# A change to a kernel

A Trainium2 kernel in raw Bass. Each change is traced through the code before it is run; then its result is given, and at the end why.

## The inputs

From the reference program:

~~~python
D_MODEL = 1024
BATCH = 1
SEQ = 256
DEPTH = 2
DEC_BATCH = 8
DEC_SEQ = 4
PAST_LEN = 2048
PAGE_SIZE = 128
D_MIX = D_MODEL
GROUP_W = D_MIX // 4
H_A = 4
HD_A = GROUP_W // H_A
CONV_W = 4
LRU_C = 8.0
H_B = 4
DK_B = GROUP_W // H_B
DV_B = GROUP_W // H_B
H_C = 4
DK_C = GROUP_W // H_C
DV_C = GROUP_W // H_C
H_D = 4
DK_D = GROUP_W // H_D
DV_D = GROUP_W // H_D
CHUNK = 64
ROPE_BASE = 10000.0
D_FF = 2816
N_EXPERTS = 8
TOP_K = 2
D_FF_EXPERT = 1408
N_DENSE = (DEPTH + 1) // 2
N_MOE = DEPTH // 2
ALPHA = (2.0 * DEPTH) ** 0.25
BETA = (8.0 * DEPTH) ** -0.25
LN_EPS = 1e-5
HEAD_EPS = 1e-6
NEG_BIG = -1e30
LB_FLOOR = 1e-30
PROJ_SIZES = (GROUP_W, GROUP_W,
              H_B * DK_B, H_B * DK_B, H_B * DV_B, H_B * DV_B, H_B, H_B,
              H_C * DK_C, H_C * DK_C, H_C * DV_C, H_C * DV_C,
              H_D * DK_D, H_D * DK_D, H_D * DV_D, H_D * DV_D)
D_IN = sum(PROJ_SIZES)
kernel_name = 'hybrid_rglru_mlstm_retnet_hgrn2_decode_step'
~~~

The reference program's inputs, by name, type and shape:

~~~text
x_prompt: float32 [1, 256, 1024]
x_sample: float32 [8, 4, 1024]
state_rglru_h: float32 [2, 8, 256]
state_rglru_conv: float32 [2, 8, 3, 256]
state_mlstm_C: float32 [2, 8, 4, 64, 64]
state_mlstm_n: float32 [2, 8, 4, 64]
state_mlstm_m: float32 [2, 8, 4]
state_ret_S: float32 [2, 8, 4, 64, 64]
state_hgrn_S: float32 [2, 8, 4, 64, 64]
w_in: float32 [2, 1024, 3592]
w_out: float32 [2, 1024, 1024]
ln_mix_g: float32 [2, 1024]
ln_mix_b: float32 [2, 1024]
ln_ffn_g: float32 [2, 1024]
ln_ffn_b: float32 [2, 1024]
conv_w: float32 [2, 4, 256]
conv_b: float32 [2, 256]
lru_wr: float32 [2, 4, 64, 64]
lru_br: float32 [2, 256]
lru_wi: float32 [2, 4, 64, 64]
lru_bi: float32 [2, 256]
lru_lambda: float32 [2, 256]
mlstm_bi: float32 [2, 4]
mlstm_bf: float32 [2, 4]
mlstm_norm_g: float32 [2, 256]
ret_norm_g: float32 [2, 256]
hgrn_lb: float32 [2, 256]
hgrn_norm_g: float32 [2, 256]
ffn_w1: float32 [1, 1024, 2816]
ffn_w3: float32 [1, 1024, 2816]
ffn_w2: float32 [1, 2816, 1024]
moe_router: float32 [1, 1024, 8]
moe_router_b: float32 [1, 8]
moe_w1: float32 [1, 8, 1024, 1408]
moe_w3: float32 [1, 8, 1024, 1408]
moe_w2: float32 [1, 8, 1408, 1024]
~~~

## The kernel

This version passes the check below. Parts that the changes do not touch are left out, as marked.

~~~python
from contextlib import ExitStack
import numpy as np
import concourse.bass as bass
from concourse import mybir
F32 = mybir.dt.float32
U32 = mybir.dt.uint32
ALU = mybir.AluOpType
ACT = mybir.ActivationFunctionType
AX_X = mybir.AxisListType.X
P = 128
D, KT = 1024, 8
SEQ, NB, DSEQ = 256, 8, 4
NS = NB * DSEQ
T = SEQ + NS
DEPTH, GW, NH, HD = 2, 256, 4, 64
# ... lines 16 to 18 left out
NPT = 28
XA, GA, QB, KB, VB, OB, QC, KC, VC, GC, QD, FD, ID, GD = range(0, NPT, 2)
ALPHA = (2.0 * DEPTH) ** 0.25
# ... lines 22 to 29 left out
NEG = -1e30
ORDER = (FD, QD, KB, QB, XA, VB, KC, QC, ID, VC, GA, GD, GC, OB)
SEVEN = (4, 5, 6, 7, 9, 10, 11, 12)
N_SEVEN = len(SEVEN)
DENSE = tuple(panel for panel in range(len(ORDER)) if panel not in SEVEN)
DENSE_SLOT = {0: 0, 1: 1, 2: 0, 3: 1, 8: 2, 13: 0}
SEVEN_BUF = (0, 1, 0, 1, 1, 0, 1, 0)
# ... lines 37 to 42 stand in the diff
TOKEN_HALVES = slice(0, TH), slice(TH, T)
LN_HALVES = TOKEN_HALVES, HALVES, HALVES[::-1]
ROWS_ORDER = (1, 0, 2)
NUP, KH, KD = 11, KT // 2, 11
HALF_OUT, HALF_DOWN = 6, 5
NCH = 4
CH, CO = D_FE // NCH, D // NCH
# ... lines 50 to 58 left out
for _name, _rows in (("ln_mix_g", 16), ("ln_mix_b", 16), ("ln_ffn_g", 16), ("ln_ffn_b", 16), ("conv_w", 16),
# ... lines 60 to 64 left out
for _name, _n in (("vectors", NVEC), ("state_cols", 160), ("gate_bias", 2 * DEPTH), ("m0", DEPTH * NB),
# ... lines 66 to 70 left out
in_ps in_ev sx_in_0 sx_in_1 sx_t sx_w sx_pe sx_ac sx_dv swap_k_in swap_q_in out_ps out_x up_ps ffn_h down_ps down_x x_ready mixed vm_ready states_stored
w_sums dw_sums x_sums h_sums ffn_pe ffn_dv ffn_ac
gate_ps gate_dv gate_ac lru_ps lru_dv lru_ac hg_ps hg_dv hg_ac ret_ps ret_dv ret_ac ml_ps ml_dv ml_ac
# ... lines 74 to 79 left out
""".split()
STEPS = {
# ... lines 82 to 90 left out
    "hg_ac": "kexp qtanh ln z0 z1 z2 z3 z4 z5 z6 ends vt sq sd",
    "ret_ps": "s01 s23 keys vt out pstate states mean var rb",
    "ret_dv": "rot_k rot_q qs w01 w23 keys y pstate states ctr rr n",
    "ret_ac": "vt sq sd",
# ... lines 95 to 114 left out
def shape_tables():
    parts, where, at = [], {}, 0
    def put(name, a):
        nonlocal at
        a = np.asarray(a, np.float32)
        full = np.zeros((P,) + a.shape[1:], np.float32)
# ... lines 121 to 177 left out
def decoder_kernel(nc, A, out, tab, where):
    with ExitStack() as ctx:
        def sb(name, shape):
            return ctx.enter_context(nc.sbuf_tensor(name, shape, F32))
        S = {n: ctx.enter_context(nc.semaphore(n)) for n in SEMAPHORES}
        def mark(name, step, l):
            return S[name], len(STEPS[name]) * l + STEPS[name].index(step) + 1
        def dense(i):
            return 2 * DENSE.index(i // 2) + i % 2
        def seven_group(name, l, q, g):
            return S[name], 3 * (N_SEVEN * l + q) + g + 1
        def seven_sum(l, q, i):
# ... lines 190 to 195 stand in the diff
                return seven_out(l, SEVEN.index(panel), 1)
            return S["in_ev"], N_IN * l + dense(2 * panel + tile % 2) + 1
        def ffn(name, step, n):
            return S[name], FFN[name].index((step, n)) + 1
        ffn_issued = {name: 0 for name in FFN}
        def ffn_done(ins, name, step, n):
# ... lines 202 to 205 left out
        def done(ins, name, step, l):
            issued[name] += 1
            assert issued[name] == mark(name, step, l)[1], (name, step, l)
            ins.then_inc(S[name], 1)
        loaded = {}
        full = [ctx.enter_context(nc.semaphore(f"slot_full_{i}")) for i in range(11)]
# ... lines 212 to 216 left out
        OV = sb("overlay", [P, 11264])
        TB = sb("tables", [P, tab.shape[1]])
        X = sb("x", [P, KT, T])[:, :, :]
# ... lines 220 to 225 left out
        SM = sb("small", [P, 600])
        LC = sb("layer_consts", [P, 16])
        PS = ctx.enter_context(nc.psum_tensor("ps", [P, 8, 512], F32))
# ... lines 229 to 235 left out
        def cut(buf, at, *shape):
            a = buf[:, at:at + int(np.prod(shape))]
            if len(shape) == 2:
                a = a.rearrange("p (a b) -> p a b", a=shape[0])
            if len(shape) == 3:
                a = a.rearrange("p (a b c) -> p a b c", a=shape[0], b=shape[1])
            if len(shape) == 4:
                a = a.rearrange("p (a b c d) -> p a b c d", a=shape[0], b=shape[1], c=shape[2])
            return a
        VE, STC, GB, M0, RW, RB = (CO_[:, at:at + n] for at, n in COLS.values())
        GB = GB.rearrange("p (k l) -> p k l", k=2)
        M0 = M0.rearrange("p (l b) -> p l b", l=DEPTH)
# ... lines 248 to 250 left out
        proj = cut(OV, 0, NPT, T)
        mixed = cut(OV, NPT * T, KT, T)
# ... lines 253 to 266 left out
        UPF = UP[:, :, :].rearrange("p a b -> p (a b)")
# ... lines 268 to 272 left out
        W2ALL = cut(OV, 0, FT, D)
# ... lines 274 to 282 left out
        GLO, GHI = cut(OV, 0, 3, D), cut(OV, 3 * D, 3, D)
        LNROWS, LNLAST = cut(MB, 5696, 2, D), cut(MB, 5696 + 2 * D, 2, CO)
        ZLAST = OV[:, 8 * D + 2 * CO:8 * D + 3 * CO]
# ... lines 286 to 296 left out
        def slot(s):
            return UP[:, s, :].rearrange("p (k n) -> p k n", k=8)
        TU = cut(OV, NPT * T, 4, KH, TH)
        UPSUM = [[cut(UPF, 8 * 2048 + 3072 * h + 1024 * i, 2, KH, P) for i in range(3)] for h in range(2)]
        UPB = [UP[:, s:s + 2, :].rearrange("p j (k n) -> p j k n", n=256) for s, _ in UP_SLOTS]
        S1B = [cut(UPF, 5 * 2048 + 2 * TH * i, 2, TH) for i in range(2)]
        S5B = cut(UPF, 5 * 2048 + 4 * TH, 2, TH)
        CB = cut(UPF, 5 * 2048 + 6 * TH, 2, 3, TH)
        TD = [cut(MB, 0, KD, TH), cut(MB, KD * TH, KD, TH), None, cut(MB, 6924, KD, TH)]
        T3D = [cut(MB, 2 * KD * TH, 2, TH), cut(MB, 2 * KD * TH + 2 * TH, 2, TH)]
        T3D += [cut(OV, (NPT + KT) * T + 2 * TH * i, 2, TH) for i in range(3)] + [cut(OV, 22 * T + 3 * TH, 1, TH)]
# ... lines 308 to 313 stand in the diff
        def panels(name):
            return [[A[name][l, i] for i in range(A[name].shape[1])] for l in range(A[name].shape[0])]
        w_in, w_out, f_w1, f_w3, f_w2 = (panels(n) for n in ("w_in", "w_out", "ffn_w1", "ffn_w3", "ffn_w2"))
        PFIN = sb("prompt_states", [P, 3, 2, HD])
        QH = sb("sample_queries", [P, 2, 2, NS])
        GE = sb("end_decay", [P, 2, 1 + NB])
        SC0 = sb("chunk_state", [P, 2, HD])
# ... lines 321 to 323 left out
        rb, rm = SM[:, 0:T], SM[:, T:2 * T]
        gsb = cut(scr, 5562 + 3 * 576, 1, T)[:, 0]
        mcol = SM[:, 2 * T:2 * T + 24].rearrange("p (t k h) -> p t k h", t=3, k=2)
# ... lines 327 to 331 left out
        QN, IS = proj[:, GD, 0:2 * NS].rearrange("p (w t) -> p w t", w=2), sb("inter_scale", [P, 2, NS])[:, :, :]
        k_hg, q_hg, b_hg = proj[:, FD:FD + 2], mixed[:, 6:8], proj[:, GA:GA + 2]
        ATALL = mixed[:, 2:6].rearrange("p k t -> p (k t)")
        AT = ATALL[:, 0:2 * NH * P].rearrange("p (c h i) -> p c h i", c=2, h=NH)
        ATs = ATALL[0:NS, 2 * NH * P:2 * NH * P + NH * NS].rearrange("p (h i) -> p h i", h=NH)
        Y_ML, Y_RET, Y_HG = (proj[:, tile:tile + 2] for tile in (KB, KC, QD))
# ... lines 338 to 341 left out
        SD_HG, RR_HG = ROWS[:, 2 * T:3 * T], SM[:, 0:T]
        SD_RET, RR_RET = ROWS[:, 0:T], SM[:, T:2 * T]
        NL = len(LEVELS) + 1
        LG, SEL, PB, GTOK = (SM[:, 24 * i:24 * i + 24].rearrange("p (t e) -> p t e", t=3) for i in range(4))
        TOP = SM[:, 96:120].rearrange("p (t e) -> p t e", t=3)
        EQ = SM[:, 120:168].rearrange("p (n t e) -> p n t e", n=2, t=3)
        PICK = SM[:, 168:216].rearrange("p (n t e) -> p n t e", n=2, t=3)
        CHOICE, ROW = (SM[:, at:at + 6].rearrange("p (n t) -> p n t", n=2) for at in (216, 222))
        E2, G1, G2, FIRST, GDIF, GLOW, GHIGH = (SM[:, 228 + 3 * i:231 + 3 * i] for i in range(7))
        ZSUM, ZMEAN, ZSQ, ZSD, HIGH, GEARLY, HLAST = (SM[:, 249 + 3 * i:252 + 3 * i] for i in range(7))
# ... lines 352 to 371 left out
        def _(sp):
            def x_half_in(i):
                k = slice(4 * i, 4 * i + 4)
                sp.dma_start(X[:, k], A["x"].rearrange("p (k t) -> p k t", k=KT)[:, k]).then_inc(S[f"x_in_{i}"], 16)
            def refill(s, key, src, nk=KT):
                loaded[key] = loaded.get(("n", s), 0) + 16
                loaded["n", s] = loaded[key]
                sp.dma_start(UP[:, s, 0:nk * 256], src).then_inc(full[s], 16)
# ... lines 380 to 383 left out
            for l in range(DEPTH):
                if l:
                    sp.wait_ge(*mark("gate_ps", "gates", l - 1))
# ... lines 387 to 398 left out
                for i in range(4):
                    if i >= 2:
                        sp.wait_ge(S["in_ps"], N_IN * l + 2 * i - 2)
                    if l == 0 and i == 0:
# ... lines 403 to 405 left out
                        sp.dma_start(UP[:, 0, 1024:2048], w_in[0][0][:, 1024:2048]).then_inc(full[0], 16)
# ... lines 407 to 417 left out
                sp.wait_ge(S["in_ps"], N_IN * l + 8)
                seven_in(1)
                sp.wait_ge(*seven_group("sx_pe", l, 0, 2))
                seven_in(2)
                sp.wait_ge(*seven_group("sx_pe", l, 1, 2))
                seven_in(3)
                sp.wait_ge(*seven_group("sx_pe", l, 2, 2))
                dense_in(8)
                sp.wait_ge(*seven_group("sx_pe", l, 3, 2))
                seven_in(4)
                sp.wait_ge(*mark("ml_ps", "states", l))
                refill(5, ("out", l, 3), w_out[l][3])
                sp.wait_ge(S["in_ps"], N_IN * l + dense(2 * 8 + 1) + 1)
                seven_in(5)
                sp.wait_ge(*seven_group("sx_pe", l, 4, 2))
                seven_in(6)
                sp.wait_ge(*seven_group("sx_pe", l, 5, 2))
                seven_in(7)
                sp.wait_ge(*seven_group("sx_pe", l, 6, 2))
                dense_in(13)
                sp.wait_ge(*seven_group("sx_pe", l, 7, 2))
                for u in range(3):
                    refill(2 + u, ("out", l, u), w_out[l][u])
                sp.wait_ge(*seven_out(l, N_SEVEN - 1, 1))
                if l == 0:
                    refill(1, ("up", 0, 1), f_w3[0][0])
                    sp.wait_ge(S["in_ps"], N_IN)
                    refill(0, ("up", 0, 0), f_w1[0][0])
                if l == 0:
                    for n in range(1, NUP):
                        if n == 1:
                            sp.wait_ge(*mark("mixed", "B", 0))
                        elif n == 2:
                            sp.wait_ge(S["out_ps"], 2)
# ... lines 452 to 493 left out
            sp.wait_ge(S["in_ps"], 2 * N_IN)
            first_pair(W1_PAIR, w1_full, w1, 0)
            sp.wait_ge(*mark("mixed", "B", 1))
            for i in range(1, 4):
                first_pair(W1_PAIR, w1_full, w1, i)
            sp.wait_ge(S["out_ps"], HALF_OUT + 1)
            first_pair(W3_PAIR, w3_full, w3, 0)
            sp.wait_ge(S["out_ps"], HALF_OUT + 2)
            first_pair(W3_PAIR, w3_full, w3, 1)
            first_down_part(1)
            sp.wait_ge(S["out_ps"], HALF_OUT + 5)
            first_pair(W3_PAIR, w3_full, w3, 2)
            sp.wait_ge(S["out_ps"], HALF_OUT + 6)
            first_pair(W3_PAIR, w3_full, w3, 3)
            first_down_part(3)
            sp.wait_ge(S["x_ready"], 6 * KT)
# ... lines 510 to 532 left out
        def _(pool):
            def weight_sum(n, i):
                w, (s1, s2, s4) = UPB[n], UPSUM[n % 2]
                a11, a12, a21, a22 = (w[:, :, k:k + KH, b:b + P] for b in (0, P) for k in (0, KH))
                if i == 0:
                    for j, s in enumerate(UP_SLOTS[n]):
                        pool.wait_ge(full[s], loaded["up", n, j])
                    pool.tensor_tensor(s1, a21, a22, ALU.add).then_inc(S["w_sums"], 1)
                if i == 1:
                    pool.wait_ge(S["w_sums"], 4 * n + 1)
                    pool.tensor_tensor(s2, s1, a11, ALU.subtract).then_inc(S["w_sums"], 1)
                if i == 2:
                    pool.tensor_tensor(a21, a11, a21, ALU.subtract).then_inc(S["w_sums"], 1)
                if i == 3:
                    pool.wait_ge(S["w_sums"], 4 * n + 2)
                    pool.tensor_tensor(s4, a12, s2, ALU.subtract).then_inc(S["w_sums"], 1)
            pool.dma_start(CO_[:, :], A["columns"]).then_inc(S["columns_in"], 16)
            pool.memset(scr[:, 5562:7866], 0.0).then_inc(S["levels_zeroed"], 1)
            for l in range(DEPTH):
# ... lines 552 to 560 left out
                if l:
                    pool.wait_ge(S["out_ps"], 1)
# ... lines 563 to 569 left out
                pool.wait_ge(*mark("ml_ac", "vt", l))
# ... lines 571 to 574 left out
                pool.wait_ge(*mark("lru_dv", "out", l))
                pool.wait_ge(*mark("hg_ac", "vt", l))
                values(VM_HG, 2)
                pool.wait_ge(*mark("ret_ac", "vt", l))
                pool.wait_ge(*mark("ml_dv", "rr", l))
# ... lines 580 to 585 left out
                pool.wait_ge(*mark("ml_dv", "states", l))
                store_states(0)
                store(out["mlstm_m"][l], M1[0:P:HR, :])
                pool.wait_ge(*mark("hg_dv", "states", l))
                store_states(2)
                pool.wait_ge(*mark("lru_dv", "out", l))
                store(out["columns"][l], OUTC[:, 0:90])
                pool.wait_ge(*mark("ret_dv", "states", l))
# ... lines 594 to 630 left out
            pool.wait_ge(S["states_stored"], 16 * DEPTH * STORES)
        @block.tensor
        def _(pe):
            def mm(o, lhsT, rhs, start=True, stop=True):
                return pe.matmul(o, lhsT, rhs, start=start, stop=stop)
# ... lines 636 to 640 left out
            def mean(q, h, evicted, count):
# ... lines 642 to 648 left out
                mm(PS[:, 6, c], tb("lnmean"), X[:, 7, c], False, True).then_inc(S["ln_mean_ps"], 1)
# ... lines 650 to 657 left out
            def tile_out(bank, w, nk, rhs, k0=0, kend=None, c=slice(0, T)):
                kend = nk if kend is None else kend
                for k in range(nk):
                    last = mm(PS[:, bank, c], w(k), rhs[:, k0 + k, c], k0 + k == 0, k0 + k == kend - 1)
                return last
            def x_half(q, h, k):
                pe.wait_ge(S["x_ready"], 2 * KT * q + KT * h + k + 1)
            def mix(l):
                A_, B_, C_ = 2, 4, 6
                def need(name, step):
                    pe.wait_ge(*mark(name, step, l))
                def end(ins, name, step):
                    done(ins, name, step, l)
                def tile_ready(i):
                    panel, bank = i // 2, i % 2
                    if bank == 0:
                        pe.wait_ge(full[DENSE_SLOT[panel]], loaded["in", l, panel])
# ... lines 675 to 677 left out
                    elif panel:
                        pe.wait_ge(S["in_ev"], N_IN * l + dense(i - 2) + 1)
                    return DENSE_SLOT[panel]
                def proj_tile(i, *cols):
# ... lines 682 to 685 left out
                    if cols[-1].stop == T:
                        last.then_inc(S["in_ps"], 1)
                def tile_piece(i, k0, k1):
# ... lines 689 to 691 left out
                    if k1 == KT:
                        last.then_inc(S["in_ps"], 1)
                def seven(q, start, end):
# ... lines 695 to 698 left out
                    for j in range(start, end):
# ... lines 700 to 702 left out
                        if j == 0:
                            pe.wait_ge(S[f"sx_in_{SEVEN_BUF[q]}"], loaded["seven", l, q])
                        if at == 0:
# ... lines 706 to 709 left out
                            else:
                                pe.wait_ge(S["in_ev"], N_IN * l + dense(2 * SEVEN[q] - 2 + bank) + 1)
                        if j == 2:
                            pe.wait_ge(S["sx_t"], 4 * l + 4)
                        if j == 3:
                            pe.wait_ge(*seven_sum(l, q, 0))
                        if j == 4:
                            pe.wait_ge(*seven_sum(l, q, 1))
                        if j == 5:
                            pe.wait_ge(*seven_sum(l, q, 2))
                        if j == 6:
                            pe.wait_ge(*seven_sum(l, q, 3))
# ... lines 722 to 724 left out
                        if j + 1 == SEVEN_GROUPS[g][1]:
                            last.then_inc(S["sx_pe"], 1)
# ... lines 727 to 882 left out
                def level_sample(bank):
                    for p in range(2):
                        for h in range(2):
                            r = slice(HD * h, HD * h + HD)
# ... lines 887 to 902 left out
                if l == 0:
# ... lines 904 to 908 left out
                    for h, sem in enumerate((S["first_panel_in"], full[0])):
                        ks = range(4 * h, 4 * h + 4)
                        pe.wait_ge(S[f"x_in_{h}"], 16)
                        for k in ks:
                            j = HR * (k % NH)
                            last = mm(PS[j:j + HR, A_, 0:T], WG[:, k, :], X[:, k], k < NH, k >= NH)
# ... lines 915 to 917 left out
                        for b in range(2):
# ... lines 919 to 921 left out
                            for k in ks:
                                last = mm(PS[:, b, 0:T], slot(0)[:, k, b * P:b * P + P], X[:, k], k == 0, k == KT - 1)
                            if h:
                                last.then_inc(S["in_ps"], 1)
                else:
                    first, second = HALVES
                    gates(first)
                    mean(1, 1, S["down_x"], HALF_DOWN)
                    proj_tile(0, first)
                    proj_tile(1, first)
# ... lines 932 to 943 stand in the diff
                need("gate_dv", "lif")
                pe.wait_ge(S["tables_in"], 16)
                level(1, B_)
                gate_cols()
                seven(0, 0, 3)
                gate_heads()
                need("gate_dv", "mcol")
# ... lines 951 to 971 left out
                keys(C_, proj[:, KB:KB + 2], "ml_ps")
# ... lines 973 to 1046 left out
                for p in range(2):
# ... lines 1048 to 1052 left out
                    for h in range(2):
                        r = slice(HD * h, HD * h + HD)
# ... lines 1055 to 1061 left out
                need("ret_ac", "vt")
# ... lines 1063 to 1086 left out
                need("ret_ac", "sq")
                head_var(B_, SQ_RET, "ret_ps")
                need("hg_dv", "rr")
                head_scale(C_, RR_HG, "hg_ps")
                proj_tile(26)
                need("ret_dv", "rr")
                head_scale(A_, RR_RET, "ret_ps")
# ... lines 1094 to 1100 stand in the diff
                    for n, k in enumerate((0, 1, 6, 7, 4, 5, 2, 3)):
                        last = mm(PS[:, bank + b, c], slot(2 + u)[:, k, b * P:b * P + P], mixed[:, k, c], n == 0, n == KT - 1)
                    if b:
                        last.then_inc(S["out_ps"], 1)
                pe.wait_ge(full[2], loaded["out", l, 0])
                for part in ((0, 1, 6, 7, 4, 5), (2, 3)):
                    for b in range(2):
# ... lines 1108 to 1121 stand in the diff
                mean(2 * l, 0, out[0], out[1] + 4)
                out_tile(2, 1, second, 4)
                out_tile(3, 0, second, 2)
                variance(2 * l, 0)
                out_tile(3, 1, second, 2)
                if l == 0:
                    def quarter(n, j, k0, b):
                        return UPB[n][:, j, k0:k0 + KH, b * P:b * P + P]
                    def product(bank, w, x, opens):
                        for k in range(KH):
                            last = pe.matmul(PS[:, bank, 0:TH], w[:, k], x(k), start=opens and k == 0, stop=k == KH - 1,
                                             skip_group_check=not opens)
                        return last
                    def up_p1(n):
                        for j in range(2):
                            pe.wait_ge(full[UP_SLOTS[n][j]], loaded["up", n, j])
                            if n >= 2:
                                pe.wait_ge(*ffn("ffn_dv", "h11", n - 2))
                            def x11(k):
                                if n == 0 and j == 0:
                                    x_half(0, 0, k)
                                return X[:, k, first]
                            last = product(2 * (n % 2) + j, quarter(n, j, 0, 0), x11, True)
                            if n == 0 and j == 0:
                                mean(0, 1, out[0], out[1] + HALF_OUT)
                        ffn_done(last, "ffn_pe", "p1", n)
                    def up_p2(n):
                        pe.wait_ge(*ffn("ffn_ac", "s1", n))
                        for j in range(2):
                            def x21(k):
                                if n == 0 and j == 0:
                                    x_half(0, 0, KH + k)
                                return X[:, KH + k, first]
                            last = product(2 * (n % 2) + j, quarter(n, j, KH, 0), x21, False)
                            if n == 0 and j == 0:
                                variance(0, 1)
# ... lines 1158 to 1172 stand in the diff
                            last = product(4 + j, UPSUM[n % 2][1][:, j], lambda k: TU[:, 1, k], True)
# ... lines 1174 to 1180 stand in the diff
                        ffn_done(last, "ffn_pe", "p7", n)
                    def up_p3(n):
                        pe.wait_ge(S["w_sums"], 4 * n + 4)
                        pe.wait_ge(S["x_ready"], 2 * KT)
                        pe.wait_ge(*ffn("ffn_ac", "s5", n))
                        for j in range(2):
# ... lines 1187 to 1193 stand in the diff
                        last.then_inc(S["up_ps"], 1)
                    up_p1(0)
                    up_p1(1)
                    up_p2(0)
                    up_p2(1)
                    up_p5(0)
                    up_p6(0)
# ... lines 1201 to 1225 left out
                    def long_product(bank, w, x, opens):
                        for k in range(KD):
                            last = pe.matmul(PS[:, bank, 0:TH], w[:, k], x(k), start=opens and k == 0, stop=k == KD - 1,
                                             skip_group_check=not opens)
# ... lines 1230 to 1241 left out
                    for m, (a, b, c) in enumerate(((2, 0, 3), (1, 5, 4), (2, 0, 3))):
                        w = WD[m % 2]
                        for j, s in enumerate(DOWN_SLOTS[m % 2]):
                            pe.wait_ge(full[s], loaded["down", m, j])
# ... lines 1246 to 1268 left out
                    def down_part(b, j, c, bank):
                        s = DOWN_SLOTS[1][j]
                        pe.wait_ge(full[s], loaded["down", 3, j])
# ... lines 1272 to 1545 left out
        def _(act):
            def f(o, i, fn, **kw):
                return act.activation(o, i, fn, **kw)
# ... lines 1549 to 1554 left out
            def squares(q, h):
                for i in range(2):
                    act.wait_ge(S["ln_xc"], 4 * q + 2 * h + i + 1)
                    c = LN_HALVES[q][h]
                    f(SQS[q][:, 4 * i:4 * i + 4, c], X[:, 4 * i:4 * i + 4, c], ACT.Square).then_inc(S["ln_sq"], 1)
# ... lines 1560 to 1563 left out
            def shift_tiles(q, l, h, b, tiles):
                c = LN_HALVES[q][h]
                for k in tiles:
                    act.wait_ge(S["ln_xn"], 2 * KT * q + KT * h + k + 1)
                    f(X[:, k, c], X[:, k, c], ACT.Identity, bias=vec[b][:, KT * l + k:KT * l + k + 1]
                      ).then_inc(S["x_ready"], 1)
            def shifts(q, l, h, b):
                deviation(q, h)
                shift_tiles(q, l, h, b, range(KT))
            def mix(l):
                def need(name, step):
                    act.wait_ge(*mark(name, step, l))
                def end(ins, name, step):
                    done(ins, name, step, l)
# ... lines 1578 to 1584 stand in the diff
                        act.wait_ge(*seven_out(l, q - 1, min(g, 1)))
                    n = SEVEN_GROUPS[g][1] - SEVEN_GROUPS[g][0]
                    f(SEVEN_OUT[g], PS[:, (3 * q + g) % 2, 0:n * TH].rearrange("p (n t) -> p n t", n=n), ACT.Copy
                      ).then_inc(S["sx_ac"], 1)
                def level(e):
                    need("hg_dv", f"x{e}")
                    left, right = level_view(XB[e % 2], LEVELS[e])
# ... lines 1592 to 1601 left out
                def values(bank, kind, name):
# ... lines 1603 to 1605 left out
                    f(dst, PS[:, bank, :].rearrange("p (t h v) -> p t h v", t=2, h=NH), ACT.Copy)
                    f(values_of(kind, slice(0, NS), 2), PS[0:NS, bank + 1, 0:256].rearrange("p (h v) -> p h v", h=NH), ACT.Copy)
                    end(f(SAMPLE_VALUES[kind], PS[:, bank + 1, 256:256 + HD], ACT.Copy), name, "vt")
                def head_dev(bank, sd, name):
                    need(name.replace("_ac", "_ps"), "var")
                    end(f(sd, PS[:, bank, 0:T], ACT.Sqrt, bias=HEAD_EPS), name, "sd")
# ... lines 1612 to 1620 left out
                end(f(q_hg, proj[:, QD:QD + 2], ACT.Tanh, scale=0.5), "hg_ac", "qtanh")
# ... lines 1622 to 1725 left out
            def up_s1(n):
                act.wait_ge(*ffn("ffn_pe", "p1", n))
# ... lines 1728 to 1730 left out
            def x_rows(t):
                n = P if t < 2 else NS
                for i in range(2):
                    act.wait_ge(S["xtk_ps"], 2 * ROWS_ORDER.index(t) + i + 1)
                    f(XTK[0:n, t, 512 * i:512 * i + 512], PS[0:n, 2 + 2 * t + i, :], ACT.Copy
                      ).then_inc(S["xtk_done"], 1)
            for l in range(DEPTH):
# ... lines 1738 to 1746 left out
                else:
# ... lines 1748 to 1752 left out
                    act.wait_ge(S["states_stored"], 16 * STORES * DEPTH)
                    x_rows(1)
                    shift_tiles(2, 1, 1, "ln_mix_b", range(KT))
                if l == 0:
                    def up_s5(n):
                        act.wait_ge(*ffn("ffn_pe", "p5", n))
# ... lines 1759 to 1761 left out
                    def up_g11(n):
                        act.wait_ge(*ffn("ffn_pe", "p2", n))
# ... lines 1764 to 1806 left out
            with act.If(sparse):
# ... lines 1808 to 1811 left out
                def rows_out(e):
# ... lines 1813 to 1815 left out
                    for g in range(NG):
                        f(YB[:, g], PS[:, (0 if e == NE - 2 else 3 * ((e + 1) % 2)) + g, 0:CO], ACT.Copy).then_inc(S["y_ev"], 1)
# ... lines 1818 to 1826 left out
                for part in range(2):
                    act.wait_ge(S["dl_step"], part + 1)
                    f(YLAST[part], PS[:, part, 0:(2 - part) * CO], ACT.Copy).then_inc(S["y_last"], 1)
# ... lines 1830 to 1841 left out
        def _(v):
            chain = [0]
            def link(ins):
                chain[0] += 1
                ins.then_inc(S["dve_chain"], 1)
                v.wait_ge(S["dve_chain"], chain[0])
            def sig(ins, s, n):
                ins.then_inc(s, 1)
                v.wait_ge(s, n)
            tt, ts, stt, cp = v.tensor_tensor, v.tensor_scalar, v.scalar_tensor_tensor, v.tensor_copy
            M, AD, SU, MX, MN = ALU.mult, ALU.add, ALU.subtract, ALU.max, ALU.min
# ... lines 1853 to 1864 left out
            s2 = N0S[:, 26:28]
# ... lines 1866 to 1893 left out
            def residual(m, c, bank, evicted):
                x2 = X[:, 2 * m:2 * m + 2, c]
                stt(x2, x2, ALPHA, PS[:, bank:bank + 2, c], M, AD).then_inc(evicted, 1)
            def tile_sum(m, c, done_by):
                v.wait_ge(*done_by)
                if m == 0:
                    link(tt(XS[:, c], X[:, 0, c], X[:, 1, c], AD))
                else:
                    link(tt(XS[:, c], XS[:, c], X[:, 2 * m, c], AD))
                    last = tt(XS[:, c], XS[:, c], X[:, 2 * m + 1, c], AD)
                    if m == 2:
                        last.then_inc(S["x_sum"], 1)
                    else:
                        link(last)
            def center(q, h):
# ... lines 1909 to 1911 left out
                for i in range(2):
                    x4 = X[:, 4 * i:4 * i + 4, c]
                    tt(x4, x4, PS[:, 6, c].unsqueeze(1).to_broadcast([P, 4, n]), SU).then_inc(S["ln_xc"], 1)
# ... lines 1915 to 1924 left out
            def scale_tiles(q, l, h, g, tiles):
                c = LN_HALVES[q][h]
                for k in tiles:
                    stt(X[:, k, c], X[:, k, c], vec[g][:, KT * l + k:KT * l + k + 1], RSTD[:, c], M, M
                        ).then_inc(S["ln_xn"], 1)
# ... lines 1930 to 1932 left out
            def mix(l):
                def need(name, step):
                    v.wait_ge(*mark(name, step, l))
# ... lines 1936 to 1968 left out
                def gate_cols():
# ... lines 1970 to 1972 left out
                    end_wait(cp(mcol[:, 2, 1, 0:1], PS[:, 6, 20:21]), "gate_dv", "mcol")
# ... lines 1974 to 2185 left out
                def token_sums():
                    if l:
                        v.wait_ge(S["x_ready"], 4 * KT)
# ... lines 2189 to 2192 left out
                    b11, b12, b21, b22 = (X[:, k:k + KH, c] for k in (0, KH) for c in TOKEN_HALVES)
                    sig(tt(TX[:, 0], b11, b12, SU), S["sx_t"], 4 * l + 1)
                    sig(tt(TX[:, 1], b22, TX[:, 0], AD), S["sx_t"], 4 * l + 2)
                    tt(TX[:, 2], b12, b22, SU).then_inc(S["sx_t"], 1)
                    tt(TX[:, 3], TX[:, 1], b21, SU).then_inc(S["sx_t"], 1)
                def panel_sums(q, steps=(0, 1, 2, 3)):
                    w11, w12, w22, w21, s2, s4, s1 = BLOCKS[SEVEN_BUF[q]]
                    if 0 in steps:
                        v.wait_ge(S[f"sx_in_{SEVEN_BUF[q]}"], loaded["seven", l, q])
                        tt(s1, w21, w22, AD).then_inc(S["sx_w"], 1)
                        v.wait_ge(*seven_sum(l, q, 0))
                    if 1 in steps:
                        tt(s2, s1, w11, AD).then_inc(S["sx_w"], 1)
                    if 2 in steps:
                        tt(w21, w21, w11, AD).then_inc(S["sx_w"], 1)
                    if 3 in steps:
                        v.wait_ge(*seven_sum(l, q, 1))
                        tt(s4, s2, w12, AD).then_inc(S["sx_w"], 1)
# ... lines 2211 to 2319 left out
                end_wait(cp(SC0[:, :, :], PS[:, 4, 0:P].rearrange("p (a v) -> p a v", a=2)), "hg_dv", "c0")
# ... lines 2321 to 2372 left out
            def down_weight_sum(m, i):
                w = WD[m % 2]
                s1, s2, s4 = (DNSUM[:, k] for k in range(3))
                a11, a12, a21, a22 = (w[:, k::2, b:b + P] for b in (0, P) for k in range(2))
                if i == 0:
                    if m == 0:
                        v.wait_ge(S["up_ps"], NUP - 1)
                    for j, s in enumerate(DOWN_SLOTS[m % 2]):
                        v.wait_ge(full[s], loaded["down", m, j])
                    tt(s1, a21, a22, AD).then_inc(S["dw_sums"], 1)
                if i == 1:
                    v.wait_ge(S["dw_sums"], 4 * m + 1)
                    tt(s2, s1, a11, SU).then_inc(S["dw_sums"], 1)
                if i == 2:
                    tt(a21, a11, a21, SU).then_inc(S["dw_sums"], 1)
                if i == 3:
                    v.wait_ge(S["dw_sums"], 4 * m + 2)
                    tt(s4, a12, s2, SU).then_inc(S["dw_sums"], 1)
            def weight_sum(n, i):
                w, (s1, s2, s4) = UPB[n], UPSUM[n % 2]
                a11, a12, a21, a22 = (w[:, :, k:k + KH, b:b + P] for b in (0, P) for k in (0, KH))
                if i == 0:
                    for j, s in enumerate(UP_SLOTS[n]):
                        v.wait_ge(full[s], loaded["up", n, j])
                    v.wait_ge(*ffn("ffn_pe", "p5", n - 2))
                    tt(s1, a21, a22, AD).then_inc(S["w_sums"], 1)
                if i == 1:
                    v.wait_ge(S["w_sums"], 4 * n + 1)
                    v.wait_ge(*ffn("ffn_pe", "p6", n - 2))
                    tt(s2, s1, a11, SU).then_inc(S["w_sums"], 1)
                if i == 2:
                    tt(a21, a11, a21, SU).then_inc(S["w_sums"], 1)
                if i == 3:
                    v.wait_ge(S["w_sums"], 4 * n + 2)
                    v.wait_ge(*ffn("ffn_pe", "p3", n - 2))
                    tt(s4, a12, s2, SU).then_inc(S["w_sums"], 1)
            def hidden_sums(g):
                k, n = 2 * g, min(2, KD - 2 * g)
                pair = hid[:, 2 * k:2 * k + 2 * n].rearrange("p (a b) t -> p a b t", b=2)
                b11, b12 = pair[:, :, 0, 0:TH], pair[:, :, 0, TH:T]
                b21, b22 = pair[:, :, 1, 0:TH], pair[:, :, 1, TH:T]
                t1, t2, t4 = (TD[i][:, k:k + n] for i in (0, 1, 3))
                v.wait_ge(S["ffn_h"], k + n)
                v.wait_ge(*ffn("ffn_dv", "h11", k + n - 1))
                sig(tt(t1, b12, b11, SU), S["h_sums"], 4 * g + 1)
                sig(tt(t2, b22, t1, SU), S["h_sums"], 4 * g + 2)
                tt(T3D[g], b22, b12, SU).then_inc(S["h_sums"], 1)
                tt(t4, b21, t2, SU).then_inc(S["h_sums"], 1)
            for l in range(DEPTH):
                mix(l)
                everything, (first, second) = slice(0, T), LN_HALVES[2 * l]
                def out_part(nth, u, c, bank):
                    v.wait_ge(S["out_ps"], HALF_OUT * l + nth)
# ... lines 2426 to 2433 stand in the diff
                center(2 * l, 0)
                out_part(5, 2, second, 4)
                fold_squares(2 * l, 0)
                if l == 0:
                    scale(0, 0, 0, "ln_mix_g")
                    out_part(6, 3, second, 2)
                    v.wait_ge(S["out_x"], HALF_OUT)
# ... lines 2441 to 2451 stand in the diff
                    scale_tiles(2, 1, 0, "ln_mix_g", range(0, 4))
                    out_part(6, 3, second, 2)
                    scale_tiles(2, 1, 0, "ln_mix_g", range(4, 6))
                    v.wait_ge(S["out_x"], 2 * HALF_OUT)
                    center(2, 1)
                    scale_tiles(2, 1, 0, "ln_mix_g", range(6, KT))
                    v.memset(SM[:, 0:270], 0.0).then_inc(S["small_zeroed"], 1)
                    scale(2, 1, 1, "ln_mix_g")
                    v.wait_ge(S["lgp_ps"], 1)
# ... lines 2461 to 2468 stand in the diff
                        after = n + 2 if n == 0 else n + 1
                        if n != 1 and after < NUP:
                            if n == 0 and i == 0:
                                v.wait_ge(S["w_sums"], 8)
                            weight_sum(after, i)
                    def up_c12(n):
                        v.wait_ge(*ffn("ffn_pe", "p3", n))
                        v.wait_ge(*ffn("ffn_dv", "u2", n))
                        ffn_done(tt(CB[:, :, 0], CB[:, :, 0], PS[:, 6:8, 0:TH], AD), "ffn_dv", "c12", n)
                    def up_u3(n):
                        v.wait_ge(*ffn("ffn_pe", "p7", n))
                        ffn_done(tt(CB[:, :, 2], S1B[n % 2], PS[:, 4:6, 0:TH], AD), "ffn_dv", "u3", n)
                    for n in range(NUP):
# ... lines 2482 to 2485 left out
                        v.wait_ge(*ffn("ffn_ac", "s1", n))
                        v.wait_ge(*ffn("ffn_pe", "p6", n))
                        ffn_done(tt(CB[:, :, 0], S1B[n % 2], PS[:, 4:6, 0:TH], AD), "ffn_dv", "u2", n)
# ... lines 2489 to 2500 left out
                        v.wait_ge(*ffn("ffn_ac", "s5", n))
                        v.wait_ge(*ffn("ffn_dv", "u3", n))
# ... lines 2503 to 2510 left out
                        rest = OV[:, 2 * n * T + TH:2 * n * T + 2 * T]
# ... lines 2512 to 2515 left out
                    def down_panel(m, a, b, c):
                        top, low = X[:, 2 * m], X[:, 2 * m + 1]
                        v.wait_ge(*ffn("ffn_pe", "d1", m))
                        ffn_done(cp(S1D, PS[:, a, 0:TH]), "ffn_dv", "ds1", m)
# ... lines 2520 to 2544 left out
                        tt(low[:, 0:TH], low[:, 0:TH], PS[:, b, 0:TH], AD).then_inc(S["down_x"], 1)
                    first, second = LN_HALVES[1]
# ... lines 2547 to 2567 left out
            cp(LGP[:, second], PS[:, 1, 0:second.stop - second.start]).then_inc(S["lgp_done"], 1)
# ... lines 2569 to 2581 left out
            tt(E2, TOP[:, :, 1], TOP[:, :, 0], SU).then_inc(S["lg_ready"], 1)
# ... lines 2583 to 2585 left out
            stt(PB[0:NS, 2], PS[0:NS, 0, 16:24], CAP - 1.0, slot0[0:NS, 2], MN, AD).then_inc(S["places_done"], 1)
# ... lines 2587 to 2613 left out
            def last_norm():
# ... lines 2615 to 2621 left out
                for t in range(2):
                    v.wait_ge(S["z_sd"], t + 1)
                    link(v.reciprocal(ZSD[:, t:t + 1], ZSD[:, t:t + 1]))
                    stt(XTK[:, t], XTK[:, t], ZSD[:, t:t + 1], LNROWS[:, 1], M, AD).then_inc(S["y_rows"], 1)
# ... lines 2626 to 2629 left out
                stt(ZLAST, ZLAST, ZSD[:, 2:3], LNLAST[:, 1], M, AD).then_inc(S["y_rows"], 1)
            before = chain[0]
            with v.If(sparse):
# ... lines 2633 to 2663 left out
                for e in range(NE):
# ... lines 2665 to 2669 left out
                    else:
# ... lines 2671 to 2680 left out
                        cp(GTR[1], PS[:, 7, 0:T]).then_inc(S["gt_ready"], 1)
# ... lines 2682 to 2698 left out
                stt(ZLAST, PS[:, 4, CO:2 * CO], 1.0, ZLAST, M, AD, accum_out=ZSUM[:, 2:3]).then_inc(S["z_total"], 1)
                last_norm()
            with v.Else():
# ... lines 2702 to 2710 left out
                ts(YE, X, ALPHA, None, M).then_inc(S["d_ye"], 1)
# ... lines 2712 to 2807 left out
    both = []
# ... lines 2809 to 2829 left out
~~~

## The check

Each version is built for the chip and then run in the instruction-level simulator with its race detector on. The run must end, and the outputs must be finite and agree with the reference within bounds. A version can fail by a data race, a semaphore race, a deadlock, NaN or inf, wrong values, a read of memory that it has not written, or a refusal by the build. The simulator fills memory that was never written with NaN and refuses most reads of bytes that still belong to an earlier tile. The race detector takes semaphore waits and drains, with what follows from them, as order. Queue order serves between TensorE's matmuls and transposes, except in the row-tile case below; on another engine it does not order a compute instruction's write after an earlier compute instruction's read, whatever the distance. It also counts as data races, when nothing orders them, two engines on one PSUM bank and 32-partition quadrant, reads included; two matmuls from different row tiles of one tiling mode into one bank and quadrant; and two Pool instructions in which different Q7 cores both read or both write the same 16 partitions, the cores being counted from each operand's start partition. A wait on an engine's compute instruction covers its earlier compute instructions. Most reads of SBUF or PSUM bytes last written under another tensor's name are refused, padding included.

## Change 1, to the kernel above

~~~diff
--- before.py
+++ after.py
@@ -37,6 +37,7 @@
 N_IN = 2 * len(DENSE)
 SEVEN_AT = (4096, 0)
 SEVEN_GROUPS = ((0, 2), (2, 5), (5, 7))
+OUT_PE, OUT_DV = "p1 p5 p6 p2 p7 p3".split(), "s1 s5 u2 u3 low".split()
 CAP, NG, GT = 96, 3, 32
 HALVES = slice(0, P), slice(P, T)
 TH = T // 2
@@ -190,6 +191,14 @@
             return S["sx_w"], 4 * (N_SEVEN * l + q) + i + 1
         def seven_out(l, q, i):
             return S["sx_dv"], 2 * (N_SEVEN * l + q) + i + 1
+        def out_pe(step):
+            return S["sx_pe"], 3 * N_SEVEN * DEPTH + OUT_PE.index(step) + 1
+        def out_dv(step):
+            return S["sx_dv"], 2 * N_SEVEN * DEPTH + OUT_DV.index(step) + 1
+        def out_sum(i):
+            return seven_sum(DEPTH - 1, N_SEVEN, i)
+        def out_tokens(i):
+            return S["sx_t"], 4 * DEPTH + i + 1
         def ev(tile, l):
             panel = ORDER.index(tile - tile % 2)
             if panel in SEVEN:
@@ -308,6 +317,9 @@
         S1D, U2D, U3D = (OV[:, 22 * T + TH * i:22 * T + TH * i + TH] for i in range(3))
         DNSUM = cut(UPF, 8 * 2048 - 192 - 3 * KD * P, 3, KD, P)
         WD = [cut(UPF, 2048 * s[0], 2 * KD, 256) for s in DOWN_SLOTS]
+        OSUM = cut(OV, 8 * T, 3, KH, P)
+        OTOK = cut(OV, 16 * T, 4, KH, TH)
+        S1O, U2O, U3O = OV[:, 24 * T:24 * T + TH], OV[:, 24 * T + TH:25 * T], SM[:, 0:TH]
         TX = cut(UPF, 7680, 4, KH, TH)
         BLOCKS = [[cut(UPF, at + 512 * j, KH, P) for j in range(7)] for at in SEVEN_AT]
         SEVEN_OUT = [cut(UPF, at, n, TH) for at, n in ((6 * 2048 + 9530, 2), (3584, 3), (6 * 2048 + 9818, 2))]
@@ -932,12 +944,14 @@
                     variance(1, 1)
                     pe.wait_ge(full[1], loaded["in", l, 1])
                     tile_out(3, lambda k: slot(1)[:, k, 0:P], KT, X, c=first)
+                    tile_out(6, lambda k: slot(1)[:, k, P:2 * P], KT, X, c=first)
                     gates(second)
                     proj_tile(0, second)
                     gate_rows()
                     proj_tile(1, second)
                     tile_out(3, lambda k: slot(1)[:, k, 0:P], KT, X, c=second).then_inc(S["in_ps"], 1)
-                for i in range(2 + l, 7):
+                    tile_out(6, lambda k: slot(1)[:, k, P:2 * P], KT, X, c=second).then_inc(S["in_ps"], 1)
+                for i in range(2 + 2 * l, 7):
                     proj_tile(i)
                 level(0, A_)
                 proj_tile(7)
@@ -1094,7 +1108,7 @@
                 proj_tile(27)
             for l in range(DEPTH):
                 mix(l)
-                pe.wait_ge(S["in_ev"], N_IN * (l + 1))
+                pe.wait_ge(*mark("ret_ac", "sd", l))
                 first, second = LN_HALVES[2 * l]
                 out = S["out_x"], HALF_OUT * l
                 def out_tile(u, b, c, bank):
@@ -1108,14 +1122,49 @@
                         for n, k in enumerate(part):
                             if b == 0 and n % 2 == 0:
                                 pe.wait_ge(S["mixed"], 4 * l + (n // 2 + 1 if len(part) > 2 else 4))
-                            last = mm(PS[:, b, 0:T], slot(2)[:, k, b * P:b * P + P], mixed[:, k], k == 0, k == 3)
+                            last = mm(PS[:, 4 + b, 0:T], slot(2)[:, k, b * P:b * P + P], mixed[:, k], k == 0, k == 3)
                 last.then_inc(S["out_ps"], 1)
+                def out_product(bank, w, x, opens, step):
+                    for k in range(KH):
+                        last = pe.matmul(PS[:, bank, 0:TH], w[:, k], x[:, k], start=opens and k == 0, stop=k == KH - 1,
+                                         skip_group_check=not opens)
+                    if step:
+                        last.then_inc(S["sx_pe"], 1)
+                    return last
                 pe.wait_ge(full[3], loaded["out", l, 1])
-                for b in range(2):
-                    out_tile(1, b, slice(0, T), 2)
+                if l < DEPTH - 1:
+                    for b in range(2):
+                        out_tile(1, b, slice(0, T), 2)
+                else:
+                    w = slot(3)
+                    low, high = TOKEN_HALVES
+                    pe.wait_ge(*mark("mixed", "B", l))
+                    out_product(2, w[:, 0:KH, 0:P], mixed[:, 0:KH, low], True, "p1")
+                    pe.wait_ge(*out_sum(0))
+                    pe.wait_ge(*out_tokens(0))
+                    out_product(6, OSUM[:, 0], OTOK[:, 0], True, "p5")
+                    pe.wait_ge(*out_sum(1))
+                    pe.wait_ge(*out_tokens(1))
+                    out_product(3, OSUM[:, 1], OTOK[:, 1], True, "p6")
+                    pe.wait_ge(*out_dv("s1"))
+                    out_product(2, w[:, KH:KT, 0:P], mixed[:, KH:KT, low], False, "p2")
+                    pe.wait_ge(*out_sum(2))
+                    pe.wait_ge(*out_tokens(2))
+                    pe.wait_ge(*out_dv("u2"))
+                    out_product(3, w[:, 0:KH, P:2 * P], OTOK[:, 2], False, "p7")
+                    pe.wait_ge(*out_sum(3))
+                    pe.wait_ge(*out_dv("s5"))
+                    out_product(6, OSUM[:, 2], mixed[:, KH:KT, high], False, "p3")
+                    pe.wait_ge(*out_tokens(3))
+                    pe.wait_ge(*out_dv("u3"))
+                    out_product(3, w[:, KH:KT, P:2 * P], OTOK[:, 3], False, None).then_inc(S["out_ps"], 1)
+                pe.wait_ge(S["in_ev"], N_IN * (l + 1))
                 for u in range(2, 4):
                     pe.wait_ge(full[2 + u], loaded["out", l, u])
-                    pe.wait_ge(out[0], out[1] + u - 1)
+                    if l < DEPTH - 1:
+                        pe.wait_ge(out[0], out[1] + u - 1)
+                    elif u == 3:
+                        pe.wait_ge(*out_dv("low"))
                     for b in range(2):
                         out_tile(u, b, first, 2 * u - 4)
                 out_tile(2, 0, second, 4)
@@ -1158,15 +1207,18 @@
                         ffn_done(last, "ffn_pe", "p2", n)
                     def up_p5(n):
                         pe.wait_ge(S["w_sums"], 4 * n + 1)
-                        pe.wait_ge(S["x_sums"], 1)
                         if n:
                             pe.wait_ge(*ffn("ffn_dv", "c12", n - 1))
+                        def t1(k):
+                            if n == 0 and k % 2 == 0:
+                                pe.wait_ge(S["x_sums"], k // 2 + 1)
+                            return TU[:, 0, k]
                         for j in range(2):
-                            last = product(6 + j, UPSUM[n % 2][0][:, j], lambda k: TU[:, 0, k], True)
+                            last = product(6 + j, UPSUM[n % 2][0][:, j], t1, True)
                         ffn_done(last, "ffn_pe", "p5", n)
                     def up_p6(n):
                         pe.wait_ge(S["w_sums"], 4 * n + 2)
-                        pe.wait_ge(S["x_sums"], 2)
+                        pe.wait_ge(S["x_sums"], 3)
                         if n:
                             pe.wait_ge(*ffn("ffn_dv", "c21", n - 1))
                         for j in range(2):
@@ -1174,7 +1226,7 @@
                         ffn_done(last, "ffn_pe", "p6", n)
                     def up_p7(n):
                         pe.wait_ge(S["w_sums"], 4 * n + 3)
-                        pe.wait_ge(S["x_sums"], 3)
+                        pe.wait_ge(S["x_sums"], 4)
                         pe.wait_ge(*ffn("ffn_dv", "u2", n))
                         for j in range(2):
                             last = product(4 + j, quarter(n, j, 0, 1), lambda k: TU[:, 2, k], False)
@@ -1187,7 +1239,7 @@
                             last = product(6 + j, UPSUM[n % 2][2][:, j], lambda k: X[:, KH + k, second], False)
                         ffn_done(last, "ffn_pe", "p3", n)
                     def up_p4(n):
-                        pe.wait_ge(S["x_sums"], 4)
+                        pe.wait_ge(S["x_sums"], 5)
                         pe.wait_ge(*ffn("ffn_dv", "u3", n))
                         for j in range(2):
                             last = product(4 + j, quarter(n, j, KH, 1), lambda k: TU[:, 3, k], False)
@@ -1578,7 +1630,7 @@
                 def tile(i):
                     n = ORDER[i // 2] + i % 2
                     act.wait_ge(S["in_ps"], N_IN * l + dense(i) + 1)
-                    f(proj[:, n], PS[:, 3 if l and i == 2 else i % 2, 0:T], ACT.Copy).then_inc(S["in_ev"], 1)
+                    f(proj[:, n], PS[:, (3, 6)[i - 2] if l and i in (2, 3) else i % 2, 0:T], ACT.Copy).then_inc(S["in_ev"], 1)
                 def seven(q, g):
                     act.wait_ge(*seven_group("sx_pe", l, q, g))
                     if N_SEVEN * l + q:
@@ -2426,8 +2478,46 @@
                     residual(u, c, bank, S["out_x"])
                     if u < 3:
                         tile_sum(u, c, (S["out_x"], HALF_OUT * l + nth))
-                out_part(1, 0, everything, 0)
-                out_part(2, 1, everything, 2)
+                if l < DEPTH - 1:
+                    out_part(1, 0, everything, 4)
+                    out_part(2, 1, everything, 2)
+                else:
+                    ow = slot(3)
+                    a11, a12, a21, a22 = (ow[:, k:k + KH, b:b + P] for b in (0, P) for k in (0, KH))
+                    b11, b12, b21, b22 = (mixed[:, k:k + KH, c] for k in (0, KH) for c in TOKEN_HALVES)
+                    s1, s2, s4 = (OSUM[:, i] for i in range(3))
+                    v.wait_ge(*mark("mixed", "B", l))
+                    v.wait_ge(full[3], loaded["out", l, 1])
+                    sig(tt(s1, a21, a22, AD), *out_sum(0))
+                    sig(tt(OTOK[:, 0], b12, b11, SU), *out_tokens(0))
+                    sig(tt(s2, s1, a11, SU), *out_sum(1))
+                    sig(tt(OTOK[:, 1], b22, OTOK[:, 0], SU), *out_tokens(1))
+                    tt(a21, a11, a21, SU).then_inc(S["sx_w"], 1)
+                    tt(OTOK[:, 2], b22, b12, SU).then_inc(S["sx_t"], 1)
+                    tt(s4, a12, s2, SU).then_inc(S["sx_w"], 1)
+                    tt(OTOK[:, 3], b21, OTOK[:, 1], SU).then_inc(S["sx_t"], 1)
+                    out_part(1, 0, everything, 4)
+                    top, low = X[:, 2], X[:, 3]
+                    v.wait_ge(*out_pe("p1"))
+                    cp(S1O, PS[:, 2, 0:TH]).then_inc(S["sx_dv"], 1)
+                    v.wait_ge(*out_pe("p5"))
+                    stt(low[:, TH:T], low[:, TH:T], ALPHA, PS[:, 6, 0:TH], M, AD).then_inc(S["sx_dv"], 1)
+                    v.wait_ge(*out_dv("s1"))
+                    v.wait_ge(*out_pe("p6"))
+                    tt(U2O, S1O, PS[:, 3, 0:TH], AD).then_inc(S["sx_dv"], 1)
+                    v.wait_ge(*out_pe("p2"))
+                    stt(top[:, 0:TH], top[:, 0:TH], ALPHA, PS[:, 2, 0:TH], M, AD)
+                    v.wait_ge(*out_pe("p7"))
+                    tt(U3O, S1O, PS[:, 3, 0:TH], AD).then_inc(S["sx_dv"], 1)
+                    v.wait_ge(*out_pe("p3"))
+                    link(stt(top[:, TH:T], top[:, TH:T], ALPHA, PS[:, 6, 0:TH], M, AD))
+                    v.wait_ge(S["out_ps"], HALF_OUT * l + 2)
+                    stt(low[:, 0:TH], low[:, 0:TH], ALPHA, PS[:, 3, 0:TH], M, AD).then_inc(S["sx_dv"], 1)
+                    v.wait_ge(*out_dv("low"))
+                    tt(top[:, TH:T], top[:, TH:T], U2O, AD)
+                    tt(low[:, TH:T], low[:, TH:T], U3O, AD)
+                    tt(low[:, 0:TH], low[:, 0:TH], S1O, AD).then_inc(S["out_x"], 1)
+                    tile_sum(1, everything, (S["out_x"], HALF_OUT * l + 2))
                 out_part(3, 2, first, 0)
                 out_part(4, 3, first, 2)
                 v.wait_ge(S["out_x"], HALF_OUT * l + 4)
@@ -2441,11 +2531,14 @@
                     center(0, 1)
                     fold_squares(0, 1)
                     rstd(0, 1)
-                    scale_tiles(0, 0, 1, "ln_mix_g", range(6))
+                    scale_tiles(0, 0, 1, "ln_mix_g", range(5))
                     x11, x12, x21, x22 = (X[:, k:k + KH, c] for k in (0, KH) for c in (first, second))
                     t1, t2, t3, t4 = (TU[:, i] for i in range(4))
+                    v.wait_ge(S["x_ready"], KT + 2)
+                    tt(t1[:, 0:2], x12[:, 0:2], x11[:, 0:2], SU).then_inc(S["x_sums"], 1)
+                    scale_tiles(0, 0, 1, "ln_mix_g", range(5, 6))
                     v.wait_ge(S["x_ready"], KT + KH)
-                    tt(t1, x12, x11, SU).then_inc(S["x_sums"], 1)
+                    tt(t1[:, 2:KH], x12[:, 2:KH], x11[:, 2:KH], SU).then_inc(S["x_sums"], 1)
                     scale_tiles(0, 0, 1, "ln_mix_g", range(6, KT))
                 else:
                     rstd(2, 0)
@@ -2461,8 +2554,8 @@
                     cp(LGP[:, first], PS[:, 0, 0:first.stop - first.start]).then_inc(S["lgp_done"], 1)
                 if l == 0:
                     v.wait_ge(S["x_ready"], 2 * KT)
-                    v.wait_ge(S["x_sums"], 1)
-                    sig(tt(t2, x22, t1, SU), S["x_sums"], 2)
+                    v.wait_ge(S["x_sums"], 2)
+                    sig(tt(t2, x22, t1, SU), S["x_sums"], 3)
                     tt(t3, x22, x12, SU).then_inc(S["x_sums"], 1)
                     tt(t4, x21, t2, SU).then_inc(S["x_sums"], 1)
                     def later_sum(n, i):
~~~

### Trace

1. Hunks in diff order.
- `OUT_PE`, `OUT_DV` and `out_pe/out_dv/out_sum/out_tokens` append counts to sx_pe, sx_dv, sx_w, sx_t.
- New views: `OSUM` (OV from 8T), `OTOK` (OV from 16T), `S1O`, `U2O` (OV 24T to 25T), `U3O` (SM 0:TH).
- Layer 1 head: tile 3 goes to bank 6 in two column halves, and the loop starts at `2 + 2 * l`.
- PE output: the in_ev wait moves later, u=0 goes to banks 4 and 5, and layer 1's u=1 becomes seven products in banks 2, 3, 6.
- Layer 0 up products: x_sums targets are renumbered.
- ACT `tile` reads bank 6 for i=3.
- DVE: layer 1 sums and recombination; t1 of layer 0 is split in two.

2. Counts. With N_SEVEN=8 and DEPTH=2, sx_pe stands at 48 and the steps are p1=49, p5=50, p6=51, p2=52, p7=53, p3=54. PE issues p1, p5, p6, p2, p7, p3, the same order. sx_dv starts at 32: s1=33, s5=34, u2=35, u3=36, low=37, and DVE increments in that order. `seven_sum(1, 8, i)` gives 65+i; the four weight sums increment sx_w in order. sx_t gives 9 to 12 in order. Each semaphore keeps one incrementing engine in the printed lines.

3. Algebra. a11, a12 are feature half 0 with k halves 0 and 1; a21, a22 are feature half 1. s1=a21+a22, s2=s1-a11, a21 becomes a11-a21, s4=a12-s2. Tokens: T1=b12-b11, T2=b22-T1, T3=b22-b12, T4=b21-T2.
Bank 2 holds P1, then P1+P2, which is C11, added to `top[:, 0:TH]`. Bank 6 holds P5 (added to low high), then P5+P3 (added to top high). Bank 3 holds P6, then P6+P7, then P6+P7+P4.
Top high is P5+P3+(P1+P6), low high is P5+(P1+P6+P7), and low low is P6+P7+P4+P1. All four are Winograd's blocks, and ALPHA is applied once to each.

4. Accumulation flags. p1, p5 and p6 open banks 2, 6, 3 with start=True; p2, p3, p7, p4 do not. No other group opens in those banks in between. Same columns 0:TH are used throughout, so the set bits make each later product add.

5. Could PE and DVE meet in a bank? p2 (bank 2) waits s1, after the copy. p7 (bank 3) waits u2, after P6 is read. p3 (bank 6) waits s5. p4 (bank 3) waits u3. DVE reads bank 2 after p2, bank 3 after p7 and out_ps 8, bank 6 after p3. While DVE reads banks 4 and 5 in `out_part(1, 0, everything, 4)`, PE is in 2, 3 or 6. Closed by those waits.

6. Can these waits form a cycle? DVE makes all sums before touching PSUM, so p1, p5, p6 run. DVE takes out_ps 7, p1, p5, p6 and gives s1, s5, u2. PE gives p2, p7 and p3, which need only sums, s1, u2, s5. DVE gives u3 after p7; PE then issues p4, and low follows. No cycle.

7. DVE hazards. Does the in-place `tt(a21, a11, a21, SU)` write after an unfinished read? s1 read a21 and was waited by `sig`; s2 likewise. s4 reads s2 after its sig. T4 reads T2 after its sig. u2 waits s1 explicitly. The final three adds follow `v.wait_ge(*out_dv("low"))`, which covers U2O, U3O, s5's low high, top high and low low. `tile_sum(1, ...)` waits out_x 8, whose increment is on the last add, so X tiles 2 and 3 are complete.

8. Slot 3 against the loader. SP refills after out_ps 8. p4 raises it only after PE passed `out_sum(3)`, and that covers DVE's reads and in-place write of slot 3. `full[3]` is waited by both PE and DVE before first use.

9. Banks 4 and 5 for u=0. Bank 4 last held `head_var(B_, SQ_RET)`, read by ACT for sd, which is the wait now placed first. PE has also waited `ret_dv` rr, covering earlier DVE readers. Later reuse by `out_tile(2, 0, second, 4)`: layer 0 waits out_x 1 at u=2; layer 1 waits low, after DVE's residual of banks 4 and 5. Banks 2 and 3 for u=3 are safe by low as well; layer 0 waits out_x 2. Banks 0 and 1 at u=2 follow the moved in_ev wait.
Bank 2 before p1 held `head_scale(A_, ...)`; "mixed" B is waited first. Bank 6 before p5 held the hg scale; DVE's s1 comes after its own wait for B.

10. Tile 3 in bank 6, layer 1. Earlier content is the mean of (1,1). The `variance` just before depends on squares, each of which waits ln_xc, so center's reads are finished. Does `gate_cols`, which uses bank 6, collide with ACT's eviction? `proj_tile(5)` goes through tile_ready, `in_ev` at N_IN+dense(3)+1, so tile 3 is evicted, unless left-out lines 675 to 677 alter it. ACT's tuple index picks bank 3 for i=2 and 6 for i=3. in_ps rises 2, 3, 4 in tile order, so the slot 1 refill at in_ps +4 is right. The banks of `gate_rows`, issued between the halves, are not printed.

11. New scratch. OSUM is 1536 floats, 2304 to 3840, over VB, OB and part of QC. OTOK is 2304 floats, 4608 to 6912, over VC, GC, QD, FD. S1O and U2O lie in ID. OB, GC and Y_HG feed mixed, so the question is whether B is its last step: PE waits 4l+4 for the last pieces, SP frees space on B. STEPS for "mixed" is not printed. PE's earlier reads are covered for SM by p1. `v.memset(SM[:, 0:270])` comes after U3O's read is waited. SP's W1 pairs, the first released by in_ps 24 and the others by B, and `first_down_part(1)`, after out_ps 8, have unprinted destinations; an overlap of a W1 pair with OV 2304 to 7200 would race, but no printed line shows one. Each new operand is written before it is read.

12. x_sums. Increments are t1 front 1, t1 rest 2, t2 3, t3 4, t4 5. p5 waits 1 at k=0 and 2 at k=2; p6, p7, p4 wait 3, 4, 5. The front needs X tiles 0 and 1 in both halves: x_ready 10, after tiles 0 to 4 are scaled, so ACT can reach it. TU overlays mixed, and `out_part(6, ...)` has already seen PE's last read. t2 waits x_sums 2, covering both parts.

13. Weighing. Values, counts, bank handovers and progress all close on printed lines. The riskiest new access is DVE's write of OSUM and OTOK over dead proj tiles, closed by `v.wait_ge(*mark("mixed", "B", l))` provided no loader or state store uses them; next is bank 6 for tile 3, closed by the in_ev wait of tile 5. The forecast is a pass, with a data race on an unprinted overlap as the main alternative.

Verdict before the run: it passes the check (chance of passing: 77 in 100).

### Result

The version passed the check.

## Why change 1 passed

A near version failed with a data race:

~~~text
PsumBankConflict: PSUM bank conflict (core 0): PE WRITE(ps) and the earlier DVE READ(ps) both use PSUM bank 2, partitions 0-31, and nothing orders them: the earlier instruction is DVE instruction #318 and engine PE is only synchronized with DVE instructions through #315.
[cut]
~~~

From that version to this one:

~~~diff
--- before.py
+++ after.py
@@ -1162,5 +1162,7 @@
                 for u in range(2, 4):
                     pe.wait_ge(full[2 + u], loaded["out", l, u])
-                    if l == DEPTH - 1 and u == 3:
+                    if l < DEPTH - 1:
+                        pe.wait_ge(out[0], out[1] + u - 1)
+                    elif u == 3:
                         pe.wait_ge(*out_dv("low"))
                     for b in range(2):
~~~

The easiest place to break is the reuse of banks 2 and 3 in the output projection. In layer 0, `out_tile(1, b, slice(0, T), 2)` fills them and DVE reads them in `out_part(2, 1, everything, 2)`. At u=3 PE writes them again, since 2*u-4 is 2. The kept line `pe.wait_ge(out[0], out[1] + u - 1)`, under `if l < DEPTH - 1`, makes PE wait for out_x 2, which that DVE residual raises.

The near version waited only under `l == DEPTH - 1 and u == 3`, so layer 0 had no out_x wait in this loop. The moved `in_ev` wait orders ACT evictions, not this DVE read. The message reports a PE write and an earlier DVE read of bank 2, with PE synchronized through #315 and the read at #318. The message does not name the layer, but the differing lines change the waits of layer 0 alone, and there the write of bank 2 in this loop is at u=3, so the pair is that write against the u=1 residual.

Layer 1 keeps `out_dv("low")`, raised after DVE's reads of banks 2, 3 and 6. Inside its seven products, s1, u2, s5 and u3 guard each reused bank.

The deciding rule stands in the check and the message: two engines on one bank and 32-partition quadrant need an order. The Trainium skill's PSUM page calls such an overlap a hardware error.

The trace in hindsight. Step 9 decided the place where the near version broke: "layer 0 waits out_x 2" recounts as 0 + 3 - 1 = 2, and low guards layer 1. Steps 5 and 6 hold for banks 2, 3 and 6. The recounts agree: sx_pe 49 to 54, sx_dv 33 to 37, sx_w 65 to 68, sx_t 9 to 12, OSUM 2304 to 3840 and OTOK 4608 to 6912.

Step 8 on slot 3, step 10 on `tile_ready` and `gate_rows`, and step 11 on the "mixed" order and loader destinations rested on left-out lines. The pass settles these doubts for the simulator only. Step 13 ranked the scratch over dead proj tiles as riskiest, while the near version failed at the bank reuse that step 9 had closed.

To carry over. When a per-layer branch replaces a PSUM handover wait, check for each layer and each loop value that the PE write to a reused bank still waits for the DVE read of its previous contents; a wait on another engine's evictions does not cover it unless that engine had itself waited for that read.
